# A change to a kernel

A Trainium2 kernel in Tile. Each change is traced through the code before it is run; then its result is given, and at the end why.

## The inputs

From the reference program:

~~~python
D_MODEL = 1024
BATCH = 1
SEQ = 1024
DEPTH = 1
D_FF = 2816
SSM_WIDTH = 512
SSM_GROUP = 16
SSM_GROUPS = SSM_WIDTH // SSM_GROUP
SSM_STATE = 64
DT_MIN = 1e-3
DT_MAX = 1e-1
ATT_HEADS = 8
ATT_HEAD_DIM = 64
ATT_WIDTH = ATT_HEADS * ATT_HEAD_DIM
GRID_W = 64
WIN_H = 8
WIN_W = 16
IN_COLS = SSM_WIDTH + 3 * ATT_WIDTH + 2 * D_MODEL
SPLITS = (SSM_WIDTH,
          SSM_WIDTH + ATT_WIDTH,
          SSM_WIDTH + 2 * ATT_WIDTH,
          SSM_WIDTH + 3 * ATT_WIDTH,
          SSM_WIDTH + 3 * ATT_WIDTH + D_MODEL)
EPS = 1e-6
NEG_INF = -1e30
kernel_name = "hybrid_s5_natten_macaron_encoder"
~~~

The reference program's inputs, by name, type and shape:

~~~text
x: float32 [1, 1024, 1024]
ffn1_norm: float32 [1, 1024]
ffn1_w_gate: float32 [1, 1024, 2816]
ffn1_w_up: float32 [1, 1024, 2816]
ffn1_w_down: float32 [1, 2816, 1024]
mix_norm: float32 [1, 1024]
w_in: float32 [1, 1024, 4096]
ssm_a_re_fwd: float32 [1, 32, 64]
ssm_a_im_fwd: float32 [1, 32, 64]
ssm_log_dt_fwd: float32 [1, 32]
ssm_b_re_fwd: float32 [1, 32, 64, 16]
ssm_b_im_fwd: float32 [1, 32, 64, 16]
ssm_c_re_fwd: float32 [1, 32, 16, 64]
ssm_c_im_fwd: float32 [1, 32, 16, 64]
ssm_a_re_bwd: float32 [1, 32, 64]
ssm_a_im_bwd: float32 [1, 32, 64]
ssm_log_dt_bwd: float32 [1, 32]
ssm_b_re_bwd: float32 [1, 32, 64, 16]
ssm_b_im_bwd: float32 [1, 32, 64, 16]
ssm_c_re_bwd: float32 [1, 32, 16, 64]
ssm_c_im_bwd: float32 [1, 32, 16, 64]
ssm_d: float32 [1, 512]
ssm_w_glu: float32 [1, 512, 512]
ssm_b_glu: float32 [1, 512]
att_rpb: float32 [1, 8, 15, 31]
w_branch_ssm: float32 [1, 512, 1024]
w_branch_att: float32 [1, 512, 1024]
w_out: float32 [1, 1024, 1024]
ffn2_norm: float32 [1, 1024]
ffn2_w_gate: float32 [1, 1024, 2816]
ffn2_w_up: float32 [1, 1024, 2816]
ffn2_w_down: float32 [1, 2816, 1024]
final_norm: float32 [1024]
~~~

## The kernel

This version passes the check below. Parts that the changes do not touch are left out, as marked.

~~~python
import itertools
import math
import concourse.bass as bass
import concourse.tile as tile
from concourse import mybir
F32 = mybir.dt.float32
F32R = mybir.dt.float32r
I32 = mybir.dt.int32
AF = mybir.ActivationFunctionType
ALU = mybir.AluOpType
PSUM = bass.MemoryType.PSUM
DRAM = bass.MemoryType.DRAM
P = 128
KD = 8
NT = 1024
HALF = 512
NF = 22
EPS = 1e-6
BIG = 1e30
G1, GM, G2, GF, DS, BG = 0, 8, 16, 24, 32, 36
NVEC = 40
# ... lines 22 to 29 left out
def hs(half):
    return slice(half * HALF, half * HALF + HALF)
RAWS, PARTS = 4, 8
FILLED, ACT, TAIL = 7, 26, 3
NP = NF // 2
FIRST = (1, 2, 6, 7, 5, 4, 3)
THEN = (1, 6, 2, 7, 5, 4, 3)
class Weights:
    def __init__(self, nc, pool):
        self.nc, self.pool = nc, pool
        self.raws, self.loaded, self.live = [], 0, 0
        self.units, self.split, self.at = [], 0, 0
        self.tiles, self.parts, self.pairs, self.jobs = {}, {}, {}, {}
    def plan(self, src):
        self.units.append(("u", len(self.raws)))
        self.raws.append(src)
    def plan_half(self, src):
        self.units.append(("h", len(self.raws)))
        self.raws.append(src)
    def plan_pairs(self, pairs, order, later=None):
        for p, q in order:
            if p not in self.pairs:
# ... lines 52 to 77 stand in the diff
            n = src.shape[1]
            raw = self.pool.tile([P, 1024], F32, tag="wr", name="wr", bufs=RAWS)
            self.nc.sync.dma_start(out=raw[:, :n], in_=src)
            self.tiles[self.loaded] = raw
            self.loaded += 1
            self.live += 1
    def drop(self, i):
        del self.tiles[i]
        self.live -= 1
    def blocks(self, p):
        st = self.pairs[p]
        if "S" in st:
            return
# ... lines 91 to 98 stand in the diff
            i = u[1]
            self.load(i + 1)
            raw = self.tiles[i]
            n = self.raws[i].shape[1]
            hi, lo = (self.pool.tile([P, 1024], F32R, tag="wp", name="wp", bufs=PARTS) for _ in (0, 1))
            cuts = [0, P, n] if self.split < 2 else [0, n]
            for a, b in zip(cuts, cuts[1:]):
                nc.scalar.copy(hi[:, a:b], raw[:, a:b])
                nc.vector.tensor_tensor(
                    out=lo[:, a:b], in0=raw[:, a:b], in1=hi[:, a:b].bitcast(F32), op=ALU.subtract
                )
            self.parts[self.split] = (hi, lo)
            self.drop(i)
        else:
            if u[0] == "h":
                i = u[1]
                self.load(i + 1)
                src = self.tiles[i][:, :HALF]
            else:
# ... lines 118 to 120 left out
                src = st["S"][q]
            t = self.pool.tile([P, 1024], F32R, tag="wp", name="wp", bufs=PARTS)
            hi, lo = t[:, :HALF], t[:, HALF:]
            nc.scalar.copy(hi, src)
            nc.vector.tensor_tensor(out=lo, in0=src, in1=hi.bitcast(F32), op=ALU.subtract)
            self.parts[self.split] = (hi, lo)
            if u[0] == "h":
                self.drop(i)
            else:
                for i, left in st["left"].items():
                    if q in left:
                        left.remove(q)
                        if not left:
                            self.drop(st["raw"] + i)
        if self.split in self.jobs:
            self.job(*self.jobs.pop(self.split))
        self.split += 1
        self.load(len(self.raws))
        if u[0] == "p":
            for v in self.units[self.split : self.split + 3]:
                if v[0] == "p" and self.loaded >= self.pairs[v[1]]["raw"] + 2:
                    self.blocks(v[1])
    def cost(self, i):
        return 2 if self.units[i][0] == "u" else 1
    def prepare(self, upto):
        while self.split < min(upto, len(self.units)):
            self.prepare_one()
    def fill(self, parts):
        while self.split < len(self.units):
            if sum(self.cost(i) for i in range(self.at - 1, self.split + 1)) > parts:
                break
            self.prepare_one()
    def next(self, ahead=2):
        if ahead is not None:
            self.prepare(self.at + 1 + ahead)
        got = self.parts.pop(self.at)
        self.at += 1
        return got
class Body:
# ... lines 160 to 163 left out
    def bank(self, name="ps"):
# ... lines 165 to 168 left out
    def square_add(self, st, h, eng=None, sl=WHOLE):
        nc, n = self.nc, h.shape[1]
        if "acc" not in st:
            st["acc"] = self.const.tile([P, HALF], F32, tag="acc", name="acc", bufs=2)
            nc.scalar.activation(out=st["acc"][:, sl], in_=h, func=AF.Square)
        else:
            sq = self.const.tile([P, HALF], F32, tag="sq", name="sq", bufs=2)
            nc.scalar.activation(out=sq[:, :n], in_=h, func=AF.Square)
            acc = st["acc"][:, sl]
# ... lines 178 to 186 left out
    def rstd(self, st, half, then=None, n=HALF, keep=True, at=0):
        nc = self.nc
        ps, m = self.bank(), n // P
        for t in range(m):
            self.mm(ps[:, 2 * t : 2 * t + 2], st["acc"][:, at + t * P : at + t * P + P], self.ones[:, 0:2])
        new = lambda x: self.const.tile([P, 8], F32, tag=x, name=x, bufs=2)
        y = self.rt[half] = new("rt")
# ... lines 194 to 200 left out
        def spread():
            ps = self.bank()
            self.mm(ps[:, :n], self.ones, diag[:, :n])
            if keep:
                self.rs[half] = self.const.tile([P, HALF], F32, tag="rs", name="rs", bufs=2)
                nc.scalar.copy(self.rs[half][:, :n], ps[:, :n])
            if then:
                then(self.rs[half] if keep else ps)
        self.defer(1, spread)
    def enter(self, h, k, half, gcol, u, pool, tag):
# ... lines 211 to 214 left out
        g = self.vecs[:, gcol + k : gcol + k + 1]
        nc.scalar.activation(out=hi, in_=h[k][half], func=AF.Copy, scale=g)
        nc.vector.scalar_tensor_tensor(
            out=lo, in0=h[k][half], scalar=g, in1=hi.bitcast(F32), op0=ALU.mult, op1=ALU.subtract
        )
        u[0][k][half], u[1][k][half] = hi, lo
    def new_u(self):
        return [[None, None] for _ in range(KD)], [[None, None] for _ in range(KD)]
    def defer(self, n, fn):
        self.later.append([n, fn])
    def poke(self):
        for item in list(self.later):
            item[0] -= 1
            if item[0] <= 0:
                self.later.remove(item)
                item[1]()
    def split(self, hi, lo, x):
        self.nc.scalar.copy(hi, x)
        self.nc.vector.tensor_tensor(out=lo, in0=x, in1=hi.bitcast(F32), op=ALU.subtract)
    def normed(self, h, gcol, u, place):
# ... lines 235 to 238 left out
        def done(d, half):
            if order[half]:
                parts(order[half][-1], half)
            order[half].append(d)
            self.square_add(sts[half], h[d][half], nc.vector)
            if len(order[half]) == KD:
# ... lines 245 to 247 left out
    def passes(self, banks, w, cols, xh, xl, ks, halves=(0, 1), first=True, last=True):
        wh, wl = w
        n = len(ks)
        for part, xs in ((wh, (xh, xl)), (wl, (xh,))):
            for i, k in enumerate(ks):
                for j, x in enumerate(xs):
                    for half in halves:
                        st = first and part is wh and i == 0 and j == 0
                        sp = last and part is wl and i == n - 1
                        self.mm(banks[half], part[:, cols(i)], x[k][half], st, sp)
                        yield
    def run(self, gen):
        for _ in gen:
            pass
    def plan_ffn(self, W, name, wg, wu, wd, plain):
        for f in range(plain):
            W.plan(wg[f])
            W.plan(wu[f])
        fs = range(plain, NF)
        order = [((name, f), q) for q in FIRST for f in fs[:2]] + [((name, f), q) for f in fs[2:] for q in THEN]
# ... lines 268 to 274 stand in the diff
        assert len(later) == NP
        W.plan_pairs({(name, f): (wu[f], wg[f]) for f in fs}, order, later)
        src = {
            1: lambda p: wd[2 * p][:, :HALF], 2: lambda p: wd[2 * p + 1][:, :HALF], 4: lambda p: wd[2 * p + 1][:, HALF:],
            5: lambda p: sums[0, p], 6: lambda p: sums[1, p], 7: lambda p: sums[2, p], 3: lambda p: sums[3, p],
        }
        for q in THEN:
            for p in range(NP):
                W.plan_half(src[q](p))
    def scale(self, x, k, half, gcol, rs):
        t = x[k][half]
        self.nc.vector.scalar_tensor_tensor(
            out=t, in0=t, scalar=self.vecs[:, gcol + k : gcol + k + 1], in1=rs, op0=ALU.mult, op1=ALU.mult
        )
    def combine(self, x, gcol=None):
        nc, T = self.nc, {}
# ... lines 291 to 296 stand in the diff
            T.setdefault(q, ([], []))
            pool, tag, n = (self.big, "b", None) if j < big else (self.tmp, "act", ACT)
            hi, lo = (pool.tile([P, HALF], F32R, tag=tag, name="tq", bufs=n) for _ in (0, 1))
            self.split(hi, lo, src[j])
            T[q][0].append(hi)
            T[q][1].append(lo)
        def parts(q, src, big):
            for j in range(4):
                part(q, j, src, big)
        def ahead():
            for j in range(4):
# ... lines 308 to 314 stand in the diff
            nc.scalar.activation(out=gh, in_=b12[j], func=AF.Copy, scale=g(j))
            nc.vector.scalar_tensor_tensor(out=d, in0=b22[j], scalar=g(j + 4), in1=gh, op0=ALU.mult, op1=ALU.subtract)
            b12[j] = gh
            f[3].append(d)
        def ahead_scaled(rs):
# ... lines 320 to 326 stand in the diff
            for j in range(4):
                self.scale(x, j + 4, 1, gcol, rs)
        def diff(o, u, v):
            for j in range(4):
                m(o[j], u[j], v[j], ALU.subtract)
        return {
            "B11": lambda: parts(1, b11, 0),
            "B21": lambda: parts(2, b21, 4),
            "ahead": ahead,
            "pre": pre,
# ... lines 337 to 366 stand in the diff
        wg, wu = W.next(1), W.next(1)
        got = []
        for half in (0, 1):
            g, u = {half: self.bank()}, {half: self.bank()}
            for k in range(KD):
                for banks, w in ((g, wg), (u, wu)):
                    self.run(self.passes(banks, w, lambda i: col(k), uh, ul, [k], (half,), k == 0, k == KD - 1))
                after(half * KD + k)
            got.append((f, g[half], u[half], half))
        return got
    def evac_plain(self, f, gate, up, half):
        nc = self.nc
        sg, a = (self.tmp.tile([P, HALF], F32, tag="act", name=n, bufs=ACT) for n in ("sg", "a"))
        nc.vector.tensor_tensor(out=sg, in0=gate, in1=self.rs[half], op=ALU.mult)
        nc.scalar.activation(out=sg, in_=sg, func=AF.Silu)
        nc.vector.tensor_tensor(out=a, in0=up, in1=self.rs[half], op=ALU.mult)
        nc.vector.tensor_tensor(out=a, in0=a, in1=sg, op=ALU.mult)
        if half == 0:
            self.half0 = a
        else:
            self.activated(f, self.half0, a, sg)
    def gate_up(self, plain, after):
        nc, W = self.nc, self.W
        fs = range(plain, NF)
        order = [(f, q) for q in FIRST for f in fs[:2]] + [(f, q) for f in fs[2:] for q in THEN]
        st = {f: {} for f in fs}
        bank_of = {1: "a", 2: "a", 6: "b", 7: "b", 4: "b", 5: "c", 3: "c"}
        add = lambda o, u, v: nc.vector.tensor_tensor(out=o, in0=u, in1=v, op=ALU.add)
        new = lambda n: self.tmp.tile([P, HALF], F32, tag="act", name=n, bufs=ACT)
        for n, (f, q) in enumerate(order):
# ... lines 397 to 399 left out
            if first:
                s[bank_of[q]] = self.bank()
# ... lines 402 to 414 left out
            elif q == 6:
                s["u"] = new("u")
                add(s["u"], s["t"], ps)
            elif q == 7:
                s["v"] = new("v")
# ... lines 420 to 429 stand in the diff
                nc.vector.tensor_tensor(out=s["t"], in0=s["t"], in1=s["a"], op=ALU.mult)
                self.activated(f, s["t"], s["u"], s["v"])
# ... lines 432 to 444 stand in the diff
            if n == last - 1:
                self.down_split(0)
        self.early = ({}, {})
        self.gate_up(plain, after)
    def down_load(self, n):
# ... lines 450 to 453 left out
    def down_split(self, n):
        raw, parts = self.early
        if n < 7 * NP and n not in parts:
            hi, lo = (self.tmp.tile([P, HALF], F32R, tag="act", name="ap", bufs=ACT) for _ in (0, 1))
            self.split(hi, lo, raw.pop(n))
            parts[n] = (hi, lo)
# ... lines 460 to 473 stand in the diff
            o = bank[:, sl]
            self.mm(o, wh[:, c], xh[:, sl], first, False, go_on)
# ... lines 476 to 488 stand in the diff
            key = {1: 0, 2: 0, 6: 1, 7: 1, 4: 1, 5: 0, 3: 0}[q]
            if first:
                banks[key] = [self.bank() for _ in range(4)]
            mine = banks[key]
            for p in range(NP - TAIL * (q == 3)):
                for n in range(at + 1, at + 5):
                    self.down_load(n)
                w = W.next(3)
                x = parts.pop(at)
                for i in range(4):
# ... lines 499 to 514 stand in the diff
            self.down_load(n)
        for n in last:
            self.down_split(n)
        ended = []
        for j, sl in enumerate(spans):
            for i in range(4):
                for n in last:
                    product(units[n - at], parts[n], i, mine[i], sl, False, n == last[-1], True)
# ... lines 523 to 531 stand in the diff
        nc.sync.dma_start(out=raw, in_=self.a["ssm_p"])
        are, aim, ldt = raw[:, 0, :], raw[:, 1, :], raw[:, 2, :]
        count = [0]
        def new():
            count[0] += 1
            return pool.tile([P, NG], F32, tag="sp", name=f"sp{count[0]}", bufs=14)
# ... lines 538 to 541 left out
        def ts(x, s1, op0, s2=None, op1=None, out=None):
            out = new() if out is None else out
            if op1 is None:
                nc.vector.tensor_scalar(out=out, in0=x, scalar1=s1, scalar2=None, op0=op0)
            else:
                nc.vector.tensor_scalar(out=out, in0=x, scalar1=s1, scalar2=s2, op0=op0, op1=op1)
# ... lines 548 to 553 left out
        def nearest(x, scale):
            n = ts(x, scale, ALU.mult, MAGIC, ALU.add)
            return ts(n, MAGIC, ALU.subtract, out=n)
# ... lines 557 to 572 left out
        def sincos(x):
# ... lines 574 to 595 left out
            tt(eb, ec, ALU.subtract, out=eb)
            tt(q, q, ALU.mult, out=q)
            ts(q, 4.0, ALU.is_equal, out=q)
            tt(ea, q, ALU.subtract, out=ea)
# ... lines 600 to 604 left out
            tt(c, s, ALU.subtract, out=c)
# ... lines 606 to 629 left out
        tt(mag, cs, ALU.mult, out=L[:, 0, 1, :])
        tt(mag, sn, ALU.mult, out=L[:, 1, 1, :])
# ... lines 632 to 637 left out
        tt(den, t, ALU.add, out=den)
# ... lines 639 to 642 left out
        tt(u, v, ALU.add, out=u)
        tt(u, t, ALU.mult, out=self.f[:, 0, :])
        tt(ni, are, ALU.mult, out=u)
        tt(nr, aim, ALU.mult, out=v)
        tt(u, v, ALU.subtract, out=u)
        tt(u, t, ALU.mult, out=self.f[:, 1, :])
        yield
        self.rho = keep.tile([P, NG], F32, name="rho")
        tt(mag, mag, ALU.mult, out=mag)
        tt(mag, mag, ALU.mult, out=mag)
        tt(mag, mag, ALU.mult, out=self.rho)
# ... lines 654 to 669 left out
    def ssm_k0(self, q):
# ... lines 671 to 692 left out
        src = bass.AP(tensor=self.k0s.tensor, offset=self.k0s.offset + q * P * P, ap=[[16 * P + 16, 8], [P, 16], [1, 16]])
# ... lines 694 to 710 left out
    def ssm_prep(self, b):
        nc, pool, st = self.nc, self.ssm, {}
# ... lines 713 to 737 left out
        ):
            t = pool.tile([P, 2, 8, 16], F32, tag=tag, name=tag, bufs=1)
            for g in (0, 1):
                pwg = lambda c: w[:, c, :, 2 * b + g].unsqueeze(2).to_broadcast([P, 8, 16])
                row = lambda x: x[:, g, :].unsqueeze(1).to_broadcast([P, 8, 16])
# ... lines 743 to 745 left out
        st.update(pad=pad, le=le, lo=lo)
        self.ss[b] = st
    def ssm_table(self, b):
        nc, pool, st = self.nc, self.ssm, self.ss[b]
# ... lines 750 to 767 left out
        nc, pool, st = self.nc, self.ssm, self.ss[b]
# ... lines 769 to 791 left out
    def ssm_loads(self, b):
        nc, pool, st = self.nc, self.ssm, self.ss[b]
# ... lines 794 to 796 left out
        for g in (0, 1):
            src = bass.AP(
# ... lines 799 to 802 left out
        nc, pool, st = self.nc, self.ssm, self.ss[b]
# ... lines 804 to 822 left out
    def ssm_scan(self, b):
        nc, pool, st = self.nc, self.ssm, self.ss[b]
# ... lines 825 to 844 left out
        s2, x2 = f(s), f(ta)
# ... lines 846 to 849 left out
        nc, pool, st = self.nc, self.ssm, self.ss.pop(b)
# ... lines 851 to 914 left out
    def ssm_inputs(self, u, pool, side):
# ... lines 916 to 918 left out
        waiting = []
        def leave(c, banks):
            z = pool.tile([P, NT], F32, tag="z", name="z", bufs=2)
            zv = z.rearrange("p (s r c) -> p c s r", s=8, r=16)
            for half in (0, 1):
                src, rs = view(banks[half]), view(self.rs[half])
                nc.vector.tensor_tensor(
                    out=zv[:, 4 * half : 4 * half + 4], in0=src[:, :, ::-1], in1=rs[:, :, ::-1], op=ALU.mult
                )
            for b in range(4):
                for g in (0, 1):
                    o = 32 * b + 16 * g
                    nc.sync.dma_start(
                        out=self.zs[4 * c + b].rearrange("(s c) g j -> g c s j", s=8)[g],
                        in_=z[o : o + 16].rearrange("p (s j) -> p s j", s=8),
                    )
        for c in range(4):
            w = W.next()
            banks = {}
            for halves in ((0,), (1,)) if c == 0 else ((0, 1),):
                banks.update({half: self.bank() for half in halves})
                ks = [*range(4, KD), *range(4)]
                self.run(self.passes(banks, w, lambda i: col(ks[i]), *u, ks, halves))
                self.poke()
            waiting.append((c, banks))
            if c:
                while self.later:
                    self.poke()
                while waiting:
                    leave(*waiting.pop(0))
            side()
    def gates(self, u):
        nc, W = self.nc, self.W
        for c in range(16):
            w = W.next()
            banks = [self.bank(), self.bank()]
# ... lines 955 to 959 left out
    def values(self, u, V):
        nc, W = self.nc, self.W
        for half in (0, 1):
            banks = [self.bank() for _ in range(4)]
# ... lines 964 to 979 left out
    def heads(self, u):
        nc, W = self.nc, self.W
        box = {}
        def queries_keys(hp, own, stage):
            got = []
            for which in (0, 1):
                w = W.next()
                banks = [self.bank(), self.bank()]
# ... lines 988 to 997 left out
                scale = 1.0 if which else -0.125
                for half in (0, 1):
                    t = stage.tile([P, HALF], F32, tag="st", name="qt", bufs=4)
# ... lines 1001 to 1008 left out
    def attend(self, V, queries_keys, box, y, s, at):
# ... lines 1010 to 1081 left out
        items = [(hp, c) for hp in range(4) for c in range(8)]
        jobs = [(y, self.sd, i, half, 0.5) for i in range(4) for half in (0, 1)]
# ... lines 1084 to 1086 left out
        held, ending = [], iter(())
# ... lines 1088 to 1120 left out
    def bias(self, h):
        nc, pool = self.nc, self.pre
        raw = pool.tile([P, 384], F32, tag="raw", name="raw", bufs=1)
        src = self.a["rpb"][h]
# ... lines 1125 to 1171 left out
    def glu(self, y, held):
        nc, W = self.nc, self.W
        for d in range(4):
            w = W.next()
            banks = [self.bank(), self.bank()]
# ... lines 1177 to 1183 left out
        for d, half, _ in held:
# ... lines 1185 to 1200 left out
        for i, (d, half, g) in enumerate(held):
# ... lines 1202 to 1208 left out
        t = pool.tile([P, HALF], F32, tag="st", name="ft", bufs=4)
        self.nc.sync.dma_start(out=t, in_=job[1][job[2], :, hs(job[3])])
        return job, t
    def fetched(self, got):
        (out, _, i, half, scale), t = got
# ... lines 1214 to 1216 left out
        nc.vector.scalar_tensor_tensor(
            out=lo, in0=t, scalar=scale, in1=hi.bitcast(F32), op0=ALU.mult, op1=ALU.subtract
        )
        out[0][i][half], out[1][i][half] = hi, lo
    def merge_ahead(self, a):
        W = self.W
        ahead, ba = self.ahead = [W.next(), W.next(1)], {}
        for d in (0, 1):
            banks = [self.bank(), self.bank()]
            col = lambda i: slice((4 + i) * P, (5 + i) * P)
            yield from self.passes(banks, ahead[d], col, *a, range(3), (0, 1), True, False)
            for half in (0, 1):
                ba[d, half] = banks[half]
    def merge(self, s, a):
        nc, W = self.nc, self.W
        mh, ml, g, bs, ended = [], [], {}, {}, []
        def load():
            if loads:
                d, half = loads.pop(0)
                ready.append((d, half))
                for i in (0, 1):
                    t = self.tmp.tile([P, HALF], F32, tag="act", name="gl", bufs=ACT) if d else self.big.tile(
                        [P, HALF], F32, tag="b", name="gl"
                    )
                    g[d, i, half] = t
                    nc.sync.dma_start(out=t, in_=self.gs[8 * i + d, :, hs(half)])
        def scaled(u):
            for i in (0, 1):
                t = g[u[0], i, u[1]]
                nc.vector.tensor_tensor(out=t, in0=t, in1=self.rs[u[1]], op=ALU.mult)
# ... lines 1247 to 1250 left out
        def product(x, w, o, half, ks=range(4), ps=None):
            banks = {half: ps or self.bank()}
            col = lambda i: slice((o + ks[i]) * P, (o + ks[i]) * P + P)
            self.run(self.passes(banks, w, col, *x, ks, (half,), 0 in ks, 3 in ks))
            return banks[half]
        loads = [(d, half) for d in range(KD) for half in (0, 1)]
        ready = []
        for _ in range(5):
            load()
        for _ in range(4):
            scaled(ready[0])
            sigmoid(ready.pop(0))
# ... lines 1263 to 1266 left out
        W.prepare(W.at + 2)
        for d in range(KD):
            w = ahead.pop(0) if ahead else W.next()
            pool, tag, n = (self.big, "b", None) if d < 4 else (self.tmp, "act", ACT)
            hi, lo = ([pool.tile([P, HALF], F32R, tag=tag, name="m", bufs=n) for _ in (0, 1)] for _ in (0, 1))
            for half in (0, 1):
                x, y = g.pop((d, 0, half)), g.pop((d, 1, half))
                ps = bs.pop((d, half)) if d < 2 else product(s, w, 0, half)
                nc.vector.tensor_tensor(out=x, in0=x, in1=ps, op=ALU.mult)
                ps = product(a, w, 4, half, (3,), ba.pop((d, half))) if d < 2 else product(a, w, 4, half)
                nc.vector.tensor_tensor(out=y, in0=y, in1=ps, op=ALU.mult)
                nc.gpsimd.tensor_tensor(out=x, in0=x, in1=y, op=ALU.add)
                while ended:
                    self.split(*ended.pop(0))
                ended.append((hi[half], lo[half], x))
                if d and ready:
                    scaled(ready[0])
                    sigmoid(ready.pop(0))
                if d and (d, half) > (1, 0):
                    load()
            mh.append(hi)
            ml.append(lo)
        self.split(*ended.pop(0))
        return mh, ml
    def project(self, m, h, done):
        nc, W = self.nc, self.W
        for half in (0, 1):
            for d in range(KD):
                w = W.next()
                ps = {half: self.bank()}
                self.run(self.passes(ps, w, lambda i: slice(i * P, i * P + P), *m, range(KD), (half,)))
                self.poke()
                nc.vector.tensor_tensor(out=h[d][half], in0=h[d][half], in1=ps[half], op=ALU.add)
                done(d, half)
    def build(self):
        nc, tc, a = self.nc, self.tc, self.a
        pool = lambda name, bufs=1, **kw: tc.tile_pool(name=name, bufs=bufs, **kw)
        with pool("const") as const, pool("w", 3) as wp, pool("big", 48) as big, pool("dram", space=DRAM) as dram, pool(
# ... lines 1305 to 1311 stand in the diff
            self.ys = scratch("ys", [4 * P, NT])
            self.rows = scratch("rows", [NG, 16, RL])
            self.k0s = scratch("k0s", [4, P, P])
            self.gs = scratch("gs", [16, P, NT])
            self.ya = scratch("ya", [4, P, NT])
            self.sd = scratch("sd", [4, P, NT])
            self.hd = scratch("hd", [KD, P, NT])
            self.tq = scratch("tq", [7, NP, P, HALF])
            self.sums = {i: scratch(f"sums{i}", [4, NP, P, HALF]) for i in (1, 2)}
            self.hm = scratch("hm", [KD, P, NT])
# ... lines 1322 to 1324 left out
            h = [self.pair(F32, "h") for _ in range(KD)]
            self.vecs = const.tile([P, NVEC], F32, name="vecs")
            nc.sync.dma_start(out=self.vecs, in_=a["vecs"])
            for k in range(KD):
                nc.sync.dma_start(out=h[k][0], in_=a["x"][k][:, hs(0)])
                if k < 2:
                    W.load(k + 1)
            for k in range(KD):
                nc.sync.dma_start(out=h[k][1], in_=a["x"][k][:, hs(1)])
# ... lines 1334 to 1340 left out
            with pool("ffn1", 2) as self.tmp:
                W.spool = self.tmp
                u = self.new_u()
                sts, sq = [{}, {}], ([], [])
                def square(k, half):
                    t = self.tmp.tile([P, HALF], F32, tag="act", name="sq", bufs=ACT)
                    nc.scalar.activation(out=t, in_=h[k][half], func=AF.Square)
                    sq[half].append(t)
# ... lines 1349 to 1352 left out
                for k in range(KD):
                    self.enter(h, k, 0, G1, u, big, "b")
# ... lines 1355 to 1358 left out
                for k in range(KD):
                    self.enter(h, k, 1, G1, u, big, "b")
                for k in range(KD):
                    square(k, 1)
                W.prepare(4)
                def after0(n):
                    if n == KD + 2:
                        self.rstd(sts[0], 0)
                def after1(n):
# ... lines 1368 to 1371 left out
                    if n == KD:
                        W.prepare(6)
                        self.evac_plain(*held.pop(0))
                        self.evac_plain(*held.pop(0))
                def after2(n):
                    if n == 4:
                        self.evac_plain(*held.pop(0))
# ... lines 1379 to 1398 stand in the diff
                    mix_done(d, half)
                    nc.sync.dma_start(out=self.hd[d][:, hs(half)], in_=h2[d][half])
                self.feed_down(h2, a["x"], done1, [WHOLE])
            with pool("keep") as keep:
                with pool("sp") as sp:
# ... lines 1404 to 1406 left out
                with pool("ssm") as self.ssm:
                    self.ss = {}
                    g = self.ssm_steps()
                    V = []
                    rest = itertools.chain(self.gates(um), self.values(um, V))
                    for n, _ in enumerate(rest):
# ... lines 1413 to 1415 left out
            yp, s, at = (([[None, None] for _ in range(4)], [[None, None] for _ in range(4)]) for _ in (0, 1, 2))
            with pool("pre") as self.pre:
# ... lines 1418 to 1420 left out
                with pool("glu") as self.tmp:
# ... lines 1422 to 1426 left out
                    rest = itertools.chain(rest, queries_keys(0, True, self.tmp))
                    for n, _ in enumerate(rest):
# ... lines 1429 to 1431 left out
                with pool("mix") as self.mix:
                    self.attend(V, queries_keys, box, yp, s, at)
            with pool("ffn2", 2) as self.tmp:
                W.spool = self.tmp
                m = self.merge(s, at)
                x = [self.pair(F32, "h2") for _ in range(KD)]
                for half in (0, 1):
                    for k in range(KD):
                        nc.sync.dma_start(out=x[k][half], in_=self.hd[k][:, hs(half)])
                sums = [{}, {}]
                steps = self.combine(x, G2)
                def entered(d, half):
                    self.square_add(sums[half], x[d][half], nc.vector)
                    nc.sync.dma_start(out=self.hm[d][:, hs(half)], in_=x[d][half])
                    if half and d > 3:
                        steps["pre"](d - 4)
                    if d == KD - 1:
                        self.defer(2, lambda: self.rstd(sums[half], half, (first, second)[half], HALF, False))
                def first(rs):
                    for k in range(KD):
                        self.scale(x, k, 0, G2, rs)
                    steps["B11"]()
                    steps["B21"]()
                def second(rs):
                    steps["ahead scaled"](rs)
                self.project(m, x, entered)
                del m
                self.feed(steps, 0)
                h = [self.pair(F32, "h3") for _ in range(KD)]
                spans = [(0, WHOLE), (1, slice(0, 256)), (1, slice(256, HALF))]
                sts, ended = [{}, {}], [0, 0, 0]
                last = len(spans) - 1
# ... lines 1464 to 1470 stand in the diff
                                out=t, in0=t, scalar=self.vecs[:, GF + k : GF + k + 1], in1=rs[:, :n],
# ... lines 1472 to 1481 stand in the diff
                    self.square_add(sts[half], t, nc.vector, sl)
                    for i in range(len(spans)) if at is None else (at,):
                        if spans[i][0] == half:
                            ended[i] += 1
                            if i < last:
                                tt = h[d][half][:, spans[i][1]]
                                nc.scalar.activation(out=tt, in_=tt, func=AF.Copy, scale=self.vecs[:, GF + d : GF + d + 1])
                    if at is not None and ended[at] == KD:
                        then = lambda rs: finish(at, rs)
                        self.defer(
                            2, lambda: self.rstd(sts[half], half, then, sl.stop - sl.start, at < last, sl.start)
                        )
                self.feed_down(h, self.hm, done2, [sl for _, sl in spans[1:]])
                while self.later:
                    self.poke()
def layout(inputs):
    import numpy as np
    f = {k: np.asarray(v) for k, v in inputs.items()}
    c = np.ascontiguousarray
    def tiles(w, n=P):
# ... lines 1502 to 1505 left out
    a["x"] = c(x.reshape(KD, P, NT))
    for i in (1, 2):
        a[f"wg{i}"] = tiles(f[f"ffn{i}_w_gate"][0])
        a[f"wu{i}"] = tiles(f[f"ffn{i}_w_up"][0])
        a[f"wd{i}"] = c(f[f"ffn{i}_w_down"][0].reshape(NF, P, 1024))
    w_in = f["w_in"][0]
    a["w_in"] = tiles(w_in)
    a["w_v"] = c(w_in[:, 1536:2048].reshape(4, 2, P, 512).transpose(0, 2, 1, 3).reshape(4, P, 1024))
    a["w_glu"] = tiles(f["ssm_w_glu"][0])
    a["w_br"] = c(np.concatenate([tiles(f["w_branch_ssm"][0]), tiles(f["w_branch_att"][0])], axis=2))
    a["w_out"] = tiles(f["w_out"][0])
    col = lambda v: v.reshape(-1, P).T
    a["vecs"] = c(
# ... lines 1519 to 1537 left out
    row = (kr >= start) & (kr < start + 8)
    near = row & (kc - qc >= -8) & (kc - qc <= 7)
    a["mask"] = c(np.stack([np.where(v, 0.0, BIG) for v in (near, row)], axis=1).astype(np.float32))
    a["ident"] = np.eye(P, dtype=np.float32)
    return a
def program(nc, arrays):
    a = {
        n: nc.dram_tensor(f"in_{n}", v.shape, mybir.dt.from_np(v.dtype), kind="ExternalInput").ap()
        for n, v in arrays.items()
    }
    out = nc.dram_tensor("out", (KD, P, NT), F32, kind="ExternalOutput").ap()
    with tile.TileContext(nc) as tc:
        Body(nc, tc, a, out).build()
def kernel(**inputs):
# ... lines 1552 to 1557 left out
    r = run_bass_kernel_spmd(nc, [{f"in_{n}": v for n, v in arrays.items()}], core_ids=[0])
    y = np.asarray(r.results[0]["out"]).reshape(1024, 64, 16).transpose(2, 1, 0).reshape(1, 1024, 1024)
    return np.ascontiguousarray(y)
~~~

## The check

Each version is built for the chip and then run in the instruction-level simulator with its race detector on. The run must end, and the outputs must be finite and agree with the reference within bounds. A version can fail by a data race, a semaphore race, a deadlock, NaN or inf, wrong values, a read of memory that it has not written, or a refusal by the build. The simulator fills memory that was never written with NaN and refuses most reads of bytes that still belong to an earlier tile. Tile gives a tile its slot at its first write; tiles of one tag take their slots in the order in which the code first writes them, while other ready work may be reordered; a deadlock over slots is found when the kernel is built. The race detector takes semaphore waits and drains, with what follows from them, as order. Queue order serves between TensorE's matmuls and transposes, except in the row-tile case below; on another engine it does not order a compute instruction's write after an earlier compute instruction's read, whatever the distance. It also counts as data races, when nothing orders them, two engines on one PSUM bank and 32-partition quadrant, reads included; two matmuls from different row tiles of one tiling mode into one bank and quadrant; and two Pool instructions in which different Q7 cores both read or both write the same 16 partitions, the cores being counted from each operand's start partition. A wait on an engine's compute instruction covers its earlier compute instructions. Most reads of SBUF or PSUM bytes last written under another tensor's name are refused, padding included.

## Change 1, to the kernel above

~~~diff
--- before.py
+++ after.py
@@ -52,26 +52,18 @@
                 self.pairs[p] = {"raw": len(self.raws)}
                 self.raws.extend(pairs[p])
                 if p in later:
-                    cols, to = later[p]
-                    self.jobs[len(self.units) + 2] = (len(self.raws), to)
-                    self.raws.extend(cols)
+                    self.jobs[len(self.units) + 2] = later[p]
             self.units.append(("p", p, q))
-    def combinations(self, a11, a12, a21, a22):
-        s1, s2, s4 = (self.spool.tile([P, HALF], F32, tag="ws4", name="ws", bufs=6) for _ in range(3))
-        m = lambda o, u, v, op: self.nc.gpsimd.tensor_tensor(out=o, in0=u, in1=v, op=op)
-        m(s1, a21, a22, ALU.add)
-        m(s2, s1, a11, ALU.subtract)
-        m(a21, a11, a21, ALU.subtract)
-        m(s4, a12, s2, ALU.subtract)
-        return {1: a11, 6: s2, 2: a12, 7: a21, 5: s1, 4: a22, 3: s4}
-    def job(self, i, to):
-        self.load(i + 2)
-        x, y = self.tiles[i], self.tiles[i + 1]
-        got = self.combinations(x[:, :HALF], y[:, :HALF], x[:, HALF:], y[:, HALF:])
-        for q, dst in to.items():
-            self.nc.sync.dma_start(out=dst, in_=got[q])
-        self.drop(i)
-        self.drop(i + 1)
+    def add(self, out, x):
+        self.nc.gpsimd.dma_start(out=out, in_=x, accum_op=ALU.add, max_dma_last_dim=2048)
+    def job(self, a, to):
+        a11, a12, a21, a22 = a
+        for q, x in ((5, a21), (7, a11), (6, a22), (3, a12)):
+            self.nc.sync.dma_start(out=to[q], in_=x)
+        self.add(to[5], a22)
+        self.add(to[7], a21)
+        self.add(to[6], to[7])
+        self.add(to[3], to[6])
     def load(self, upto):
         while self.loaded < min(upto, len(self.raws)) and self.live < RAWS:
             src = self.raws[self.loaded]
@@ -91,8 +83,16 @@
         i = st["raw"]
         self.load(i + 2)
         x, y = self.tiles[i], self.tiles[i + 1]
-        st["S"] = self.combinations(x[:, :HALF], x[:, HALF:], y[:, :HALF], y[:, HALF:])
-        st["left"] = {0: {1, 2}, 1: {4, 7}}
+        s3, s2, s4 = (self.spool.tile([P, HALF], F32, tag="ws4", name="ws", bufs=6) for _ in range(3))
+        a, b = self.raws[i], self.raws[i + 1]
+        for t, src in ((s3, a[:, :HALF]), (s2, b[:, HALF:]), (s4, a[:, HALF:])):
+            self.nc.sync.dma_start(out=t, in_=src)
+        self.add(s3, b[:, :HALF])
+        self.add(s2, s3)
+        self.add(y[:, :HALF], b[:, HALF:])
+        self.add(s4, s2)
+        st["S"] = {1: x[:, :HALF], 6: s2, 2: x[:, HALF:], 7: s3, 5: y[:, :HALF], 4: y[:, HALF:], 3: s4}
+        st["left"] = {0: {1, 2}, 1: {4, 5}}
     def prepare_one(self):
         nc, u = self.nc, self.units[self.split]
         if u[0] == "u":
@@ -268,7 +268,7 @@
         sums = self.sums[name]
         later = {
             (name, plain + 2 + p * (NF - plain - 3) // NP): (
-                (wd[2 * p], wd[2 * p + 1]), {q: sums[i, p] for i, q in enumerate((5, 6, 7, 3))}
+                tuple(wd[2 * p + j][:, hs(i)] for i in (0, 1) for j in (0, 1)), {q: sums[i, p] for i, q in enumerate((5, 6, 7, 3))}
             )
             for p in range(NP)
         }
@@ -291,6 +291,9 @@
         self.T = T
         m = lambda o, u, v, op: nc.vector.tensor_tensor(out=o, in0=u, in1=v, op=op)
         b11, b12, b21, b22 = ([x[4 * i + j][n] for j in range(4)] for i, n in ((0, 0), (0, 1), (1, 0), (1, 1)))
+        less = lambda o, u, v: nc.vector.scalar_tensor_tensor(
+            out=o, in0=u, scalar=-1.0, in1=v, op0=ALU.mult, op1=ALU.subtract
+        )
         f = {2: [], 3: []}
         small = lambda: self.tmp.tile([P, HALF], F32, tag="act", name="tf", bufs=ACT)
         def part(q, j, src, big):
@@ -308,7 +311,7 @@
                 f[3].append(small())
                 f[2].append(small())
                 m(f[3][j], b22[j], b12[j], ALU.subtract)
-                m(f[2][j], f[3][j], b11[j], ALU.add)
+                less(f[2][j], f[3][j], b11[j])
         g = lambda k: self.vecs[:, gcol + k : gcol + k + 1]
         def pre(j):
             gh, d = (self.big.tile([P, HALF], F32, tag="b", name="tf") for _ in (0, 1))
@@ -320,7 +323,7 @@
             for j in range(4):
                 f[2].append(small())
                 m(f[3][j], f[3][j], rs, ALU.mult)
-                m(f[2][j], f[3][j], b11[j], ALU.add)
+                less(f[2][j], f[3][j], b11[j])
                 part(6, j, f[2], 4)
             for j in range(4):
                 m(b12[j], b12[j], rs, ALU.mult)
@@ -337,30 +340,35 @@
             "ahead scaled": ahead_scaled,
             "T2": lambda: parts(6, f[2], 4),
             "T3": lambda: parts(7, f[3], 4),
-            "t1": lambda: diff(b12, b12, b11),
+            "t1": lambda: diff(b12, b11, b12),
             "T1": lambda: parts(5, b12, 4),
-            "t4": lambda: diff(f[2], b21, f[2]),
+            "t4": lambda: [less(f[2][j], f[2][j], b21[j]) for j in range(4)],
             "T4": lambda: parts(4, f[2], 4),
             "B22": lambda: parts(3, b22, 2),
         }
     def activated(self, f, t, u, v):
-        m = lambda o, x, y, op: self.nc.vector.tensor_tensor(out=o, in0=x, in1=y, op=op)
         to = lambda q, x: self.nc.sync.dma_start(out=self.tq[q - 1, f // 2], in_=x)
+        def sum_to(q, o, x, y, sign=1.0):
+            def go():
+                self.nc.vector.scalar_tensor_tensor(
+                    out=o, in0=x, scalar=sign, in1=y, op0=ALU.mult, op1=ALU.subtract
+                ) if sign < 0 else self.nc.vector.tensor_tensor(out=o, in0=x, in1=y, op=ALU.subtract)
+                to(q, o)
+            self.todo.append(go)
         if f % 2 == 0:
             to(1, t)
-            m(v, u, t, ALU.subtract)
-            to(5, v)
+            sum_to(5, v, t, u)
             self.held = (t, u)
         else:
             t0, u0 = self.held
             to(2, t)
             to(3, u)
-            m(v, u, u0, ALU.subtract)
-            to(7, v)
-            m(u0, v, t0, ALU.add)
-            to(6, u0)
-            m(t0, t, u0, ALU.subtract)
-            to(4, t0)
+            sum_to(7, v, u, u0)
+            sum_to(6, u0, v, t0, -1.0)
+            sum_to(4, t0, u0, t, -1.0)
+    def work(self, n=1):
+        for _ in range(min(n, len(self.todo))):
+            self.todo.pop(0)()
     def gate_up_plain(self, f, uh, ul, after):
         W = self.W
         col = lambda i: slice(i * P, i * P + P)
@@ -420,10 +428,10 @@
                 add(s["v"], s["t"], ps)
             elif q == 5:
                 add(s["v"], s["v"], ps)
-                nc.scalar.activation(out=s["v"], in_=s["v"], func=AF.Silu)
+                nc.scalar.activation(out=s["v"], in_=s["v"], func=AF.Silu, scale=-1.0)
             elif q == 4:
                 add(s["t"], s["t"], ps)
-                nc.scalar.activation(out=s["t"], in_=s["t"], func=AF.Silu)
+                nc.scalar.activation(out=s["t"], in_=s["t"], func=AF.Silu, scale=-1.0)
             elif q == 3:
                 add(s["u"], s["u"], ps)
                 nc.vector.tensor_tensor(out=s["u"], in0=s["u"], in1=s["v"], op=ALU.mult)
@@ -432,13 +440,17 @@
                 st[f] = None
             W.fill(FILLED)
             after(n)
-    def feed(self, steps, plain):
-        rest = {2: ("T3", "t1"), 5: ("T1", "t4"), 7: ("T4",), 9: ("B22",)}
+            if n > 3:
+                self.work()
+    def feed(self, steps, plain, others={}):
+        rest = {2: ("T3",), 4: ("t1",), 5: ("T1", "t4"), 7: ("T4",), 9: ("B22",)}
         last = 7 * (NF - plain) - 1
         def after(n):
             self.poke()
             for x in rest.get(n, ()):
                 steps[x]()
+            if n in others:
+                others[n]()
             if n == last - 5:
                 for i in range(2):
                     self.down_load(i)
@@ -460,14 +472,16 @@
     def feed_down(self, h, src, done, spans):
         nc, W = self.nc, self.W
         parts = self.early[1]
-        for half in (1, 0):
-            for k in range(KD):
+        loads = [(k, half) for ks, half in ((range(4), 1), (range(4, KD), 0), (range(4, KD), 1), (range(4), 0)) for k in ks]
+        def load():
+            if loads:
+                k, half = loads.pop(0)
                 nc.sync.dma_start(out=h[k][half], in_=src[k][:, hs(half)])
         blocks = {
             1: (((0, 1), (1, 0), (1, 1)), False), 6: (((0, 1),), False), 2: (((0, 0),), True),
             7: (((1, 1),), False), 5: (((1, 1),), True), 4: (((1, 0),), True),
         }
-        banks, todo = {}, []
+        banks, todo = {}, self.todo
         def product(w, x, i, bank, sl, first, last, go_on):
             (wh, wl), (xh, xl) = w, x
             c = slice(i * P, i * P + P)
@@ -476,13 +490,11 @@
             self.mm(o, wh[:, c], xl[:, sl], False, False, go_on)
             self.mm(o, wl[:, c], xh[:, sl], False, last, go_on)
         def add(i, row, half, bank, ends, sl=WHOLE):
-            t = h[4 * row + i][half][:, sl]
-            nc.vector.scalar_tensor_tensor(out=t, in0=bank[:, sl], scalar=0.5, in1=t, op0=ALU.mult, op1=ALU.add)
+            t, c = h[4 * row + i][half][:, sl], (0.5, -0.5)[row]
+            nc.vector.scalar_tensor_tensor(out=t, in0=bank[:, sl], scalar=c, in1=t, op0=ALU.mult, op1=ALU.add)
             if ends:
                 done(4 * row + i, half, sl)
-        def work(n):
-            for _ in range(min(n, len(todo))):
-                todo.pop(0)()
+        work = self.work
         at = 0
         for q in THEN:
             first = q in (1, 6, 5)
@@ -499,16 +511,16 @@
                     product(w, x, i, mine[i], WHOLE, first and p == 0, p == NP - 1, not first)
                 for n in (at + 1, at + 2):
                     self.down_split(n)
+                load()
                 work(2 if q == 6 or p < 2 else 1)
                 self.poke()
                 at += 1
             if q != 3:
-                work(len(todo))
+                work(NF)
                 into, ends = blocks[q]
                 for row, half in into:
                     for i in range(4):
                         todo.append(lambda i=i, row=row, half=half, mine=mine, ends=ends: add(i, row, half, mine[i], ends))
-        work(len(todo))
         last = range(at, at + TAIL)
         units = [W.next(1 if n == at + TAIL - 1 else 2) for n in last]
         for n in last:
@@ -523,9 +535,11 @@
                 while ended:
                     add(*ended.pop(0))
                 ended.append((i, 0, 1, mine[i], True, sl))
+                work()
                 self.poke()
         while ended:
             add(*ended.pop(0))
+        work(NF)
     def ssm_params(self, pool, keep):
         nc = self.nc
         raw = pool.tile([P, 3, NG], F32, name="sraw")
@@ -1305,7 +1319,7 @@
             "psum", 8, space=PSUM
         ) as psum, tc.manual_schedule():
             self.const, self.big, self.psum = const, big, psum
-            self.later, self.rs, self.rt = [], {}, {}
+            self.later, self.todo, self.rs, self.rt = [], [], {}, {}
             self.W = W = Weights(nc, wp)
             scratch = lambda name, shape: dram.tile(shape, F32, name=name)
             self.zs = scratch("zs", [NB, P, 2, P])
@@ -1379,20 +1393,26 @@
                         self.evac_plain(*held.pop(0))
                     if n in more:
                         steps[more[n]]()
+                    if n > 8:
+                        self.work()
                 held = self.gate_up_plain(0, *u, after0)
                 add_up(1)
+                for half in (0, 1):
+                    for k in range(KD):
+                        nc.scalar.activation(
+                            out=h[k][half], in_=h[k][half], func=AF.Copy, scale=self.vecs[:, G1 + k : G1 + k + 1]
+                        )
                 held += self.gate_up_plain(1, *u, after1)
                 for half in (0, 1):
                     for k in range(KD):
-                        self.scale(h, k, half, G1, self.rs[half])
+                        t = h[k][half]
+                        nc.vector.tensor_tensor(out=t, in0=t, in1=self.rs[half], op=ALU.mult)
                 steps = self.combine(h)
                 more = {6: "B11", 8: "ahead", 12: "B21"}
                 held += self.gate_up_plain(2, *u, after2)
                 W.fill(FILLED)
                 steps["T2"]()
-                self.evac_plain(*held.pop(0))
-                self.evac_plain(*held.pop(0))
-                self.feed(steps, 3)
+                self.feed(steps, 3, {0: lambda: self.evac_plain(*held.pop(0)), 3: lambda: self.evac_plain(*held.pop(0))})
                 h2 = [self.pair(F32, "h") for _ in range(KD)]
                 mix_done = self.normed(h2, GM, um, ((big, "b"), (big, "b")))
                 def done1(d, half, sl):
@@ -1464,7 +1484,7 @@
                 def finish(at, rs):
                     half, sl = spans[at]
                     n = sl.stop - sl.start
-                    for k in range(KD):
+                    def leave(k):
                         t = h[k][half][:, sl]
                         if at == last:
                             nc.vector.scalar_tensor_tensor(
@@ -1472,10 +1492,15 @@
                                 op0=ALU.mult, op1=ALU.mult,
                             )
                         else:
-                            nc.gpsimd.tensor_tensor(out=t, in0=t, in1=rs[:, :n], op=ALU.mult)
+                            nc.vector.tensor_tensor(out=t, in0=t, in1=rs[:, :n], op=ALU.mult)
                         o = half * HALF
                         eng = nc.scalar if at == last and k % 2 else nc.sync
                         eng.dma_start(out=self.out[k][:, o + sl.start : o + sl.stop], in_=t)
+                    for k in range(KD):
+                        if at:
+                            leave(k)
+                        else:
+                            self.todo.append(lambda k=k: leave(k))
                 def done2(d, half, sl):
                     t = h[d][half][:, sl]
                     at = spans.index((half, sl)) if (half, sl) in spans else None
~~~

### Trace

1. Diff, hunk by hunk.
- `plan_pairs`: `jobs` holds `(cols, to)`; wd columns leave `raws`.
- `combinations` goes; `add` is an accumulating DMA on gpsimd; `job` builds `sums` (DRAM) by DMA.
- `blocks`: tag `ws4` (6 bufs) filled by sync DMA and accumulates; `left[1]` becomes `{4, 5}`.
- `later`: tuple of four wd slices.
- `combine`: `less` = -in0 - in1; t1, t4, T2 signs.
- `activated`: sums deferred into `todo`; `work`.
- `gate_up`: Silu with `scale=-1.0`, one `work()` when n > 3.
- `feed`: t1 moves to n=4; `others`.
- `feed_down`: h loads spread; c = -0.5 for row 1; shared todo; flush before the tail removed.
- `build`: G1 applied to h early, rs later; f=2 evacuated inside feed; `finish(0)` leaves through todo on vector.

2. Weight algebra. Old: S1 = a21+a22, S2 = S1-a11, S3 = a11-a21, S4 = a12-S2. New: s3 = a11+a21, s2 = a22+s3, y's left half = a21+a22, s4 = a12+s2. Is this consistent? Negate row two of A: S1 = -(a21+a22), S2 = -(a11+a21+a22), S3 = a11+a21, S4 = a12+a11+a21+a22. New operands 5, 6 and 4 are the negatives of those, while 7, 3, 1, 2 match. T1, T2 and T4 must therefore flip and output row two comes out negated.

3. The gate side. `less(f[2][j], f[3][j], b11[j])` gives -(T3+b11) = -T2. `diff(b12, b11, b12)` gives b11-b12 = -T1. t4: -f2-b21 = T2-b21, against the old b21-T2: flipped. T3 is unchanged. Row two is wg since the pair is `(wu[f], wg[f])`. The C22 value `v` (q 5) and the C21 value `t` (q 4) get Silu of -x; `u` and `a` keep sign. Consistent.

4. The down side. `sum_to(5, v, t, u)`: t-u, flipped. `sum_to(7, v, u, u0)` is unchanged. `sum_to(6, u0, v, t0, -1.0)`: -v-t0, flipped. `sum_to(4, t0, u0, t, -1.0)`: -u0-t = T2-t, flipped from t-T2. `tuple(... for i in (0, 1) for j in (0, 1))` yields wd[2p] left, wd[2p+1] left, wd[2p] right, wd[2p+1] right, which are a11, a12, a21, a22 as the old call passed them. Job: to[5] = a21+a22, to[7] = a11+a21, to[6] = a22+to[7], to[3] = a12+to[6]. Output `(0.5, -0.5)[row]` undoes row two; the tail adds only row 0. Signs agree.

5. Accumulating DMAs. The Trainium skill's DMA page says an accumulate reads its destination and writes later, that two DMAs through one engine are unordered, and that accumulation needs the GpSimd queue. `add` uses `nc.gpsimd.dma_start`. Does `self.add(s2, s3)` see the finished s3? s3 and s2 are pool tiles, and `sums` is `scratch`, a DRAM pool tile; each is named in out or in_, so the framework puts a semaphore wait on every RAW and WAW pair, including sync fill then gpsimd add. Destinations are filled before each add, so none is an unwritten read. In y, q 4 reads the right half, the accumulate touches the left, and s3 takes a21 from DRAM. All operands are F32, no cast, and rows are 512 elements (2048 bytes). How the builder treats `max_dma_last_dim` is not shown.

6. Slots `wr` and `ws4`. FIRST places f0/f1 in units 0-13. x drops after q 2, y after q 4 in both versions, because q 5 precedes q 4 in FIRST and THEN. `blocks` for the third pair first fires after unit 11 (looking at 12, 13, 14): q 7 and q 6 reads of both pairs are already issued, so four of six `ws4` slots are free and three are needed. Steady state: blocks(f3) after unit 18, f2 still holding at most s4. `live < RAWS` bounds `wr`: x2,y2,x3,y3 make four, x4 follows the drop of x2. No slot waits on a later access.

7. Deferred sums and `act` (26). Plain part: f0's sum 5 is queued in after1; f1 adds three at after2 n=4; works at n=9..15 give seven pops for four items. Occupancy at n=8: B11 8 + ahead 8 + f0 3 + f1 3 = 22. In feed: 16 before n=0; f2 adds its tiles at 0 and 3; at n=7, B11 8 + f[2] 4 + held 2 + two times (t, a, u, v) 8 = 22, then T4 frees four and B22 takes four: 22. Middle: f3 queues three at n=12, popped at 12, 13, 14; f4's sum 5 at 15, long before f5 overwrites u0. About 19 there. Does FIFO protect u0? Sum 7 reads it before sum 6 writes it; sum 5 read it earlier.

8. End of the gate loop. f=21 queues three at the last n; one pops there. The others pop in `feed_down` at q=1, p=0 with `work(2)`. Loads by then reach n=4, all of q 1; the q 6, p=10 entry is load 21, so its store is issued first. Closed.

9. PSUM for f=2. Four banks stay held; n=0 opens a fifth, after(0) evacuates two, n=1 opens another, after(3) frees the last two, n=4,5 open two. Even in rotation, n=8 takes the slot freed at n=0. Readers wait on matmuls through the tile tracking.

10. Spread h loads. Eleven in q 1: (0-3, half 1), (4-7, half 0), (4-6, half 1). The q 1 adds start in q 6, p=0, where `load()` precedes `work(2)` and brings (7, 1). (0-3, half 0) arrives in q 6, p=1..4, and is first added after q 2. No add meets an unwritten h.

11. Removed flush. After q 4, four adds remain; q 3 pops two at p=0 and two at p=1. In ffn2 this completes span 0: deferred 2, rstd at p=2, spread at p=3, `finish(0)` queues eight leaves. Pops at p=4..7 take four, the tail's eight `work()` calls take the rest, `work(NF)` follows. The rstd bank comes after the q 4 banks are read. `rs` has two buffers; span 1 uses the other one.

12. Early G1. `enter` calls for both halves and the squares precede `gate_up_plain(0)`; h is scaled by g after it, by rs after plain 1. Lines of after1 are partly left out; printed ones do not read h. The product g·h·rs is the same.

13. Weighing: no sign, slot, bank or first-write failure follows. The riskiest new access is `self.add(to[6], to[7])`, DRAM onto DRAM right behind its own producer; the tracked tiles `sums` with their generated semaphores close it. Forecast: the version should pass, with the accumulate's builder checks the remaining doubt.

Verdict before the run: it passes the check (chance of passing: 82 in 100).

### Result

The version passed the check. It also gave the right result on a Trainium2 chip.

## Why change 1 passed

A near version deadlocked:

~~~text
DeadlockException: Deadlock detected!
Tile v_993 (needed by I-994, InstTensorTensor from kernel.py::402) is waiting for a slot of tag 'act' of pool 'ffn1' (bufs=26); all of that tag's slots are held by a_505, a_511, a_631, a_637, a_814, a_884, sg_510, sg_636, sg_883, t_805, t_832, tf_687, tf_691, tf_695, tf_699, tq_656, tq_657, tq_660, tq_661, tq_664, tq_665, tq_668, tq_669, u_903, u_927, v_976.
Tile wr_1091 (needed by I-1092, InstDMACopy from kernel.py::72) is waiting for a slot of tag 'wr' (without tag= or offset=, a tile's tag is its name) of pool 'w' (bufs=4); all of that tag's slots are held by wr_766, wr_771, wr_908, wr_932.
[cut]
~~~

From that version to this one:

~~~diff
--- before.py
+++ after.py
@@ -56,5 +56,5 @@
             self.units.append(("p", p, q))
     def add(self, out, x):
-        self.nc.gpsimd.dma_start(out=out, in_=x, accum_op=ALU.add)
+        self.nc.gpsimd.dma_start(out=out, in_=x, accum_op=ALU.add, max_dma_last_dim=2048)
     def job(self, a, to):
         a11, a12, a21, a22 = a
@@ -441,5 +441,5 @@
             W.fill(FILLED)
             after(n)
-            if n > 12:
+            if n > 3:
                 self.work()
     def feed(self, steps, plain, others={}):
@@ -1394,4 +1394,6 @@
                     if n in more:
                         steps[more[n]]()
+                    if n > 8:
+                        self.work()
                 held = self.gate_up_plain(0, *u, after0)
                 add_up(1)
~~~

The tightest place is tag `act`, 26 slots. A sum left in `todo` keeps its operands' slots, and `v` is first written in the gate loop at `q == 7`, before the T4 of that trip.

The near version's gate loop popped only `if n > 12`, and its `after2` had no pops. Its message shows 26 held: eight `tq` (likely B11), four `tf` (likely `f[2]`), likely three each for the first three plain columns (`a_505`, `sg_510`, `a_511`; `a_631`, `sg_636`, `a_637`; `a_814`, `sg_883`, `a_884`), and `t`, `u`, `v` of the next two columns without the second `v`: 8 + 4 + 9 + 5. The wanted `v_993` is likely that second one, at n = 7. The pops that would free the nine stand behind it in code order, which `tc.manual_schedule()` keeps on VectorE, so nothing moves. The `wr` wait is likely a consequence.

Here `if n > 8: self.work()` in `after2` drains the four queued sums at 9 to 12, and `if n > 3: self.work()` issues the next sum at n = 4. At n = 7 the count is then likely 8 + 4 + 2 + 6 = 20. Either edit alone was not run. The rule, that each engine issues its instructions in code order, comes from `tc.manual_schedule()` in `build`. Since the near version's build ended in this deadlock, the runs do not show whether the `max_dma_last_dim` hunk was needed.

The trace in hindsight. The forecast was right. Step 7 decided it: seven pops for four queued sums, then one pop per trip. Its false words are "two times (t, a, u, v) 8 = 22": the near message holds only `t`, `u`, `v` for those columns at that point, so the count at n = 7 is 6 + 8 + 4 + 2 = 20. The error was on the safe side. The printed `bank_of` and `s[bank_of[q]] = self.bank()` make `s["a"]` a PSUM bank, so no `act` slot is due for it unless lines 402 to 414, left out, move it. Without it, "About 19 there" recounts to 20 at n = 12 and 19 at n = 14. The result settles step 5's doubt: the builder accepts the accumulating DMAs, and the chip run agrees. Recounts of steps 6, 8, 10 and 11 hold.

To carry over. When a change defers work that is the last reader of pool tiles, count the tag's slots held by the queue at each later first write, and check that enough queued items are issued, in code order, before that write.
